# A change to a kernel

A Trainium2 kernel in raw Bass. Each change is traced through the code before it is run; then its result is given, and at the end why.

## The inputs

From the reference program:

~~~python
D_MODEL = 1024
BATCH = 1
SEQ = 256
DEPTH = 1
HEAD_DIM = 64
SWA_HEADS = 4
SWA_KV_HEADS = 2
SWA_WINDOW = 128
SWA_BLOCK = 128
MOBA_HEADS = 4
MOBA_BLOCK = 256
MOBA_TOPK = 3
MOBA_QCHUNK = 64
DN_HEADS = 4
DN_HEAD_DIM = 128
DN_CONV = 4
DN_CHUNK = 64
D_FF = 2816
FFN_CONV = 3
NORM_EPS = 1e-6
NEG_INF = -1e30
SWA_Q = SWA_HEADS * HEAD_DIM
SWA_KV = SWA_KV_HEADS * HEAD_DIM
MOBA_W = MOBA_HEADS * HEAD_DIM
DN_W = DN_HEADS * DN_HEAD_DIM
MIX_WIDTH = SWA_Q + MOBA_W + DN_W
IN_SPLIT_SIZES = (SWA_Q, SWA_KV, SWA_KV, MOBA_W, MOBA_W, MOBA_W, 3 * DN_W, DN_W, DN_HEADS, DN_HEADS)
IN_WIDTH = SWA_Q + 2 * SWA_KV + 3 * MOBA_W + 4 * DN_W + 2 * DN_HEADS
N_META = 16
CHUNK = 128
PAD = CHUNK - N_META
CONF_WIDTH = D_MODEL
CONF_KERNEL = 31
SSM_INNER = 2 * D_MODEL
SSM_HEAD_DIM = 64
SSM_HEADS = SSM_INNER // SSM_HEAD_DIM
SSM_GROUPS = 4
SSM_STATE = 128
SSM_CONV = 7
XBC_WIDTH = SSM_INNER + 2 * SSM_GROUPS * SSM_STATE
N_BRANCHES = 2
N_EXPERTS = 16
CAPACITY_FACTOR = 2
def setup_inputs(seed=0):
    out = dict(first_inputs(seed))
    for name, value in second_inputs(seed + 1).items():
        if name != "x":
            out[name + "_2"] = value
    return out
def setup_inputs(seed=0):
    import zlib
    import numpy as np
    out = dict(_drawn_inputs(seed))
    spreads = {}
    factors = {'ffn_conv_b': 2.843,
     'w_norm_mix_2': 4.709,
     'b_conf_dw_2': 5.786,
     'conf_ln_g_2': 8.0,
     'conf_ln_b_2': 8.0,
     'b_ssm_conv_2': 5.005,
     'ssm_d_2': 8.0,
     'w_ssm_norm_2': 6.922,
     'w_norm_ffn_2': 6.382,
     'w_norm_final_2': 2.951}
    for name, (base, spread) in spreads.items():
        noise = np.random.default_rng([zlib.crc32(name.encode()), seed]).standard_normal(out[name].shape)
        drawn = base * np.exp(spread * noise) if base else spread * noise
        out[name] = __import__('jax').numpy.asarray(drawn.astype(out[name].dtype))
    for name, factor in factors.items():
        out[name] = (out[name] * factor).astype(out[name].dtype)
    return out
~~~

## The kernel

This version passes the check below. Parts that the changes do not touch are left out, as marked.

~~~python
from contextlib import ExitStack
import concourse.bass as bass
from concourse import mybir
F32 = mybir.dt.float32
ALU = mybir.AluOpType
ACT = mybir.ActivationFunctionType
AX = mybir.AxisListType.X
P = 128
S = 256
META = 16
T = META + S
D = 1024
DC = D // P
# ... lines 14 to 17 left out
NH = 8
# ... lines 19 to 21 left out
SH = 32
SG = 4
# ... lines 24 to 29 left out
TOK = [(0, META), (META, P), (META + P, P)]
# ... lines 31 to 37 left out
_n = 0
for _name, _rows in PAR_ROWS:
# ... lines 40 to 46 stand in the diff
    PANELS[_name] = _n
    _n += _count
PANELS_N = _n
# ... lines 50 to 62 stand in the diff
             "aff_turned": ("PX_done", 12), "c0_ready": ("rn_sum", 4), "cb_done": ("bB_done", 2),
             "centred": ("ba_copied", 1), "conf_conv": ("ba_ready", 1), "conf_ready": ("bd_ready", 2),
             "conv6": ("conv_ready", 1), "csig_ready": ("expG_read", 1), "dt_copied": ("gate_w", 1),
             "dt_done": ("ba_done", 1), "dt_exp": ("exps_ready", 2), "dt_ln": ("ez_ready", 1),
             "dt_neg": ("heads_copied", 2), "dt_w": ("kb_ready", 2), "dta_ready": ("mixed_ready", 1),
# ... lines 68 to 72 left out
             "lg_copied": ("scores_read", 2), "lg_done": ("heads_done", 2), "lg_exp": ("raw1_ready", 1),
             "lg_shifted": ("shifted", 2), "ln_ready": ("silu_ready", 2), "m_ready": ("BT_ready", 14),
# ... lines 75 to 86 stand in the diff
        after = {name: count for name, (_, count) in CONTINUES.items()}
        def ev(name):
            name = CONTINUES[name][0] if name in CONTINUES else name
            if name not in events:
                events[name] = ctx.enter_context(nc.semaphore(name))
            return events[name]
        arena = ctx.enter_context(nc.sbuf_tensor("arena", [P, 53000], F32))
# ... lines 94 to 107 left out
        G = [psum[:, 4 + b, :] for b in range(4)]
        hT = cut(DC, T)
        ident, m_gt, m_lt = cut(P), cut(P), cut(P)
        m_le, one_row, m_ge = cut(P), cut(META + P), cut(P)
        ones = one_row[:, 0:P]
        mask_f = arena[:, top[0] - 3 * P - META:top[0] - P - META]
        mask_b = arena[:, top[0] - 2 * P - META:top[0]]
        par = cut(PAR_N)
        esmall = cut(64)
# ... lines 117 to 124 stand in the diff
        def pcol(name, i=0):
            return par[:, PAR[name] + i:PAR[name] + i + 1]
        def pdyn(name, i):
            return par[:, bass.ds(i + PAR[name], 1)]
        uT = cut(DC, T)
# ... lines 130 to 141 left out
        bias = cut(NH, S)
# ... lines 143 to 187 left out
        cc = cut(DC, T)
        raw_cf = cut(16, T)
        gts = raw_cf
        zT = cut(16, T)
        xraw = [cut(6, T + 6) for _ in range(2)]
        gq = [cut(6, T) for _ in range(2)]
# ... lines 194 to 196 left out
        m_f2 = cut(8, P)
        m_b2 = cut(8, T)
# ... lines 199 to 203 left out
        mask_f0, mask_b0, d16 = cut(T), cut(META), cut(META)
# ... lines 205 to 208 left out
        dts = cut(3, 2 * SH)
        rrow = cut(T)
        rep16 = cut(8, META)
        ssum = cut(T)
        assert top[0] <= 53000
# ... lines 214 to 225 stand in the diff
        six = sq.rearrange("p a b -> p (a b)")[:, 0:6 * T].rearrange("p (a b) -> p a b", a=6)
        scr = nc.dram_tensor("scr", [4, 2, 8, T], F32).ap()
# ... lines 228 to 389 left out
        def _(pe):
# ... lines 391 to 422 left out
            def sum_parts(bank, src, chunks, width):
                for c in range(chunks):
                    ins = mm(bank[:, 0:width], ones, src[:, c, 0:width], start=c == 0, stop=c == chunks - 1)
                return ins
# ... lines 427 to 444 left out
            for qb in range(2):
# ... lines 446 to 463 left out
                nt = NH * (qb + 1)
# ... lines 465 to 555 left out
            pe.wait_ge(ev("u_copied"), 1)
# ... lines 557 to 559 left out
            ins.then_inc(ev("st1_done"), 1)
# ... lines 561 to 564 left out
            pe.wait_ge(ev("st1_copied"), 1)
            pe.wait_ge(ev("wT_copied"), 1)
# ... lines 567 to 577 left out
            for b in range(2):
                mm(use(2 + b, "ro_ln", b + 1), ones, sq_dn[:, b * 512:(b + 1) * 512],
                   start=True, stop=True).then_inc(ev("ro_sum"), 1)
            pe.wait_ge(ev("mixed_ready"), 1)
            dense_panels(4, lambda c: mixed[:, c, :], S)
            for norm in range(2):
                pe.wait_ge(ev("sq_ready"), 4 + norm)
                sum_parts(use(norm, "rs_ready", 2 + norm), sq, DC, S).then_inc(ev("sum_ready"), 1)
# ... lines 586 to 603 left out
            sum_parts(use(2, "rs_ready", 4), sq, DC, S).then_inc(ev("sum_ready"), 1)
            pe.wait_ge(ev("sq_ready"), 7)
            sum_parts(use(0, "rs_ready", 5), sq, DC, T).then_inc(ev("sum_ready"), 1)
# ... lines 607 to 616 stand in the diff
                pe.wait_ge(slot_loaded[k], 16 * (m + 1))
                pe.wait_ge(copied[k], m)
# ... lines 619 to 624 left out
            def mid_panels(kinds):
                for kind, _ in kinds:
                    if kind == "out":
                        pe.wait_ge(ev("conf_ready"), after["conf_ready"] + 1)
# ... lines 629 to 656 stand in the diff
                    mm(bank[:, 0:T], flat(sel[:, 8 * g:8 * g + 8, :]), rrow[0:64, :], start=True, stop=True)
                    mm(bank[:, T:T + n0], flat(sel[:, 32 + 8 * g:40 + 8 * g, :]), rrow[0:64, 0:n0], start=True,
                       stop=True).then_inc(ev("meta_done"), 1)
            def ssm_turn(g):
                q = gq[g % 2]
                pe.wait_ge(ev("g6_ready"), after["g6_ready"] + g + 1)
                if g == 0:
                    pe.wait_ge(ev("w0_ready"), after["w0_ready"] + SG)
                for ck, at in ((0, L1), (1, L2)):
                    for b in range(4):
                        ins = nc.tensor.transpose(G[ck][:, b * P:(b + 1) * P], q[:, b, at], ident)
                    ins.then_inc(ev("xt_done"), 1)
                pe.wait_ge(ev("x0_ready"), after["x0_ready"] + g + 1)
                for b in range(4):
                    ins = mm(G[2][:, b * P:(b + 1) * P], x0rep[:, b, :], ident, start=True, stop=True)
                ins.then_inc(ev("xt_done"), 1)
            def ssm_cb(g):
                q = gq[g % 2]
                for ck, lhs in enumerate((q[:, 4, L1], q[:, 4, L2], x0rep[:, 4, :])):
                    pe.wait_ge(ev("x_ready"), after["x_ready"] + 3 * g + ck + 1)
                    ins = mm(G[ck][:, 0:T], lhs, q[:, 5, :], start=True, stop=True)
                ins.then_inc(ev("cb_done"), 1)
            def ssm_y(g):
                pe.wait_ge(ev("m_ready"), after["m_ready"] + g + 1)
                for b in range(4):
# ... lines 682 to 688 left out
                    mm(bank[:, 0:n0], xb[:, 0, b * P:(b + 1) * P], m_b0, start=False, stop=False, skip_group_check=True)
                    ins = mm(bank[:, 0:T], xf[:, 0, b * P:(b + 1) * P], m_f0, start=False, stop=True, skip_group_check=True)
# ... lines 691 to 697 stand in the diff
                into = pair[(base + g) % 2]
                pe.wait_ge(slot_loaded[k], 16 * (n[0] // 2 + 1))
                if j == 0:
                    pe.wait_ge(copied[(base + g) % 2], (base + g) // 2 + (g // 2))
                pe.wait_ge(ev("yn_ready"), 2 * j + 2)
                for b in range(2):
                    for c in range(DC):
                        ins = mm(into[:, b, 0:T], slot8[k][:, c, b * P:(b + 1) * P], zT[:, 8 * j + c, :],
# ... lines 706 to 719 stand in the diff
                    pe.wait_ge(ev("conf_conv"), after["conf_conv"] + 1)
# ... lines 721 to 728 stand in the diff
                    mid_panels(MID_B[g][0:2])
                    if g == 1:
# ... lines 731 to 738 stand in the diff
                    ssm_sum(3)
            for i in range(5, 8):
                out_half(i)
# ... lines 742 to 760 left out
            for q in range(6):
                ck, half = q // 2, q % 2
                t0, nt = TOK[ck]
# ... lines 764 to 784 left out
            def gather(x):
                for c in range(DC):
                    bank = G[2 * (c % 2)]
                    at = x * DC + c
                    if at >= 2:
                        pe.wait_ge(ev("xg_ready"), after["xg_ready"] + at - 1)
# ... lines 791 to 853 left out
        def _(act):
# ... lines 855 to 875 left out
            def sigmoid_ln(tmp, x, name):
                A(tmp, x, ACT.Abs)
                act.drain()
                A(tmp, tmp, ACT.Exp, scale=-1.0)
                act.drain()
                A(tmp, tmp, ACT.Ln, bias=ones[0:tmp.shape[0], 0:1]).then_inc(ev(name + "_ln"), 1)
# ... lines 882 to 945 left out
            for ck, dst in ((0, vn0), (1, vn1)):
                act.wait_ge(ev("u_done"), ck + 1)
                A(dst.rearrange("p a b -> p (a b)"), G[ck], ACT.Copy).then_inc(ev("u_copied"), 1)
            act.wait_ge(ev("wT_done"), 1)
            A(wT.rearrange("p a b -> p (a b)"), G[2], ACT.Copy).then_inc(ev("wT_copied"), 1)
            act.wait_ge(ev("st1_done"), 1)
            A(st1.rearrange("p a b -> p (a b)"), G[3], ACT.Copy).then_inc(ev("st1_copied"), 1)
            for ck in range(2):
# ... lines 954 to 956 left out
                A(oT[:, :, ck * P:(ck + 1) * P], G[ck].rearrange("p (a b) -> p a b", a=4), ACT.Copy).then_inc(ev("o_copied"), 1)
            act.drain()
            A(sq_dn[:, 0:1024], oT.rearrange("p a b -> p (a b)"), ACT.Square).then_inc(ev("sq_ready"), 1)
# ... lines 960 to 962 left out
            for b in range(2):
                act.wait_ge(ev("ro_sum"), b + 1)
                A(ro[:, b * 512:(b + 1) * 512], G[2 + b], ACT.Ln, scale=1.0 / P, bias=eps_t).then_inc(ev("ro_ln"), 1)
            act.drain()
            A(ro, ro, ACT.Exp, scale=-0.5).then_inc(ev("ro_ready"), 1)
# ... lines 968 to 970 left out
            A(sq[:, :, 0:S], mT, ACT.Square).then_inc(ev("sq_ready"), 1)
            norm_scale(2, 0, S)
            act.wait_ge(ev("res_ready"), 1)
            A(sq[:, :, 0:S], hT[:, :, META:T], ACT.Square).then_inc(ev("sq_ready"), 1)
            norm_scale(3, 1, S)
            base = n[0]
            with act.Fori(0, 11) as i:
                for j in range(2):
                    k, m = (base + j) % 2, (base + j) // 2
                    act.wait_ge(panel_done[k], i + (m + 1))
                    A(raw_ff[:, bass.ds(i * 2 + FB * j, 2), 2:2 + S], pair[k][:, :, 0:S], ACT.Copy).then_inc(copied[k], 1)
# ... lines 982 to 985 left out
            with act.Fori(0, 4) as i:
# ... lines 987 to 992 left out
                A(fT[:, bass.ds(i * 2, 2), :], pair[base % 2][:, :, 0:S], ACT.Copy).then_inc(copied[(base + 1) % 2], 1)
            n[0] += 8
            act.drain()
            A(sq[:, :, 0:S], fT, ACT.Square).then_inc(ev("sq_ready"), 1)
            norm_scale(4, 2, S)
            act.wait_ge(ev("h1_ready"), 1)
# ... lines 999 to 1005 stand in the diff
                act.wait_ge(panel_done[k], m + 1)
                A(d, pair[k][:, :, 0:T], ACT.Copy).then_inc(copied[k], 1)
                n[0] += 1
            def copy_mid(kinds):
                for kind, j in kinds:
                    if kind == "xbc":
                        g, b = j // 3, 2 * (j % 3)
                        copy_panel(xraw[g % 2][:, b:b + 2, 3:3 + T])
                    else:
                        copy_panel({"conf": raw_cf, "z": zT, "gate": gts, "out": bcf}[kind][:, 2 * j:2 * j + 2, :])
            def first_taps(g):
                act.drain()
                for b, blk in enumerate((4 * g, 4 * g + 1, 4 * g + 2, 4 * g + 3, g + 16, g + 20)):
                    ins = A(gq[g % 2][:, b, :], xraw[g % 2][:, b, 0:T], ACT.Identity, scale=pcol("ssm_w", blk),
                            bias=pcol("ssm_b", blk))
                ins.then_inc(ev("tap_ready"), 1)
# ... lines 1022 to 1028 left out
            def arg_exp(tmp, name, count, done):
                act.wait_ge(ev(name + "_arg"), count)
                A(tmp, tmp, ACT.Exp).then_inc(ev(done), 1)
            def load_rows(g):
                act.dma_start(flat(rbc.rearrange("p a b c -> p a (b c)")),
                              scr[g].rearrange("(o a) b c -> o (a b c)", o=1).to_broadcast([P, 2 * 8 * T])).then_inc(ev("rbc_loaded"), 16)
            def cross_decays(g):
                act.wait_ge(ev("g6_ready"), after["g6_ready"] + g + 1)
                A(x0rep.rearrange("p b (r s) -> p b r s", r=8),
                  gq[g % 2][:, 0:5, 0:META].unsqueeze(2).to_broadcast([P, 5, 8, META]), ACT.Copy).then_inc(ev("x0_ready"), 1)
# ... lines 1039 to 1043 left out
                for h in range(8):
                    A(m_b2[:, h, 0:META + P], rbc[:, 1, h, 0:META + P], ACT.Exp,
                      bias=nct[:, 1, 32 + 8 * g + h:33 + 8 * g + h])
            def own_decays(g):
# ... lines 1048 to 1051 left out
                A(m_f2, m_f2, ACT.Exp).then_inc(ev("w_done"), 1)
                if g < 3:
                    act.wait_ge(ev("w_done"), after["w_done"] + g + 1)
                    load_rows(g + 1)
            def z_ln(g):
# ... lines 1057 to 1086 stand in the diff
                A(w0[:, g, 0:META], w0[:, g, 0:META], ACT.Exp).then_inc(ev("w0_ready"), 1)
# ... lines 1088 to 1099 stand in the diff
                if g == 3:
                    z_ln(3)
                own_decays(g)
                if g == 3:
                    sigmoid_ln(gate_t, gts[:, 0:DC, :], "gates")
                    act.wait_ge(ev("z_arg"), 4)
                    A(zt_last, zt_last, ACT.Exp).then_inc(ev("z_exp"), 1)
                    act.wait_ge(ev("gates_arg"), 1)
                    A(gts[:, 0:DC, :], gate_t, ACT.Exp).then_inc(ev("gsig_ready"), 1)
# ... lines 1109 to 1111 left out
                else:
# ... lines 1113 to 1119 left out
                    act.wait_ge(ev("y_done"), after["y_done"] + 4 * g + 4)
                    z_ln(g)
                    if g == 1:
                        act.wait_ge(ev("centred"), after["centred"] + 1)
                        A(conf_t, cc, ACT.Square).then_inc(ev("sq_ready"), 1)
# ... lines 1125 to 1131 left out
                    act.wait_ge(ev("conv6"), after["conv6"] + g + 2)
# ... lines 1133 to 1136 left out
                    if g == 1:
                        act.wait_ge(ev("conf_scaled"), 1)
                        for c in range(DC):
                            A(cc[:, c, :], cc[:, c, :], ACT.Identity, bias=pcol("ln_b", c))
                        act.drain()
                    arg_exp(six, "group", g + 2, "sig6")
                    if g == 1:
                        sigmoid_ln(conf_t, cc, "conf")
# ... lines 1145 to 1153 stand in the diff
            act.wait_ge(ev("ssum_ready"), 1)
            A(rs[:, 0:T], ssum, ACT.Ln, scale=1.0 / (2 * D), bias=eps_t)
            act.drain()
            A(rs[:, 0:T], rs[:, 0:T], ACT.Exp, scale=-0.5).then_inc(ev("rs_ready"), 1)
            for i in range(4):
                act.wait_ge(ev("hpart_ready"), i + 1)
                A(sq[:, 2 * i:2 * i + 2, :], hT[:, 2 * i:2 * i + 2, :], ACT.Square).then_inc(ev("hsq_ready"), 1)
            norm_scale(7, 1, T)
            act.dma_start(wfin, a["w_norm_final_2"].rearrange("(a n) -> a n", a=1).to_broadcast([P, D])).then_inc(ev("wfin_loaded"), 16)
            act.wait_ge(ev("hn_turned"), after["hn_turned"] + 2)
            for q in range(6):
                nt = TOK[q // 2][1]
                act.wait_ge(ev("hn_turned"), after["hn_turned"] + q + 1)
                A(hn_tok[0:nt, q // 2, (q % 2) * 512:(q % 2 + 1) * 512], G[2 + q % 2][0:nt, :], ACT.Copy).then_inc(ev("hn_tok_copied"), 1)
                if q == 1:
                    act.wait_ge(ev("lg_shifted"), after["lg_shifted"] + 1)
                    A(lg, lg, ACT.Exp).then_inc(ev("lg_exp"), 1)
            def copy_gathered(x):
                for c in range(DC):
                    act.wait_ge(ev("gathered"), after["gathered"] + x * DC + c + 1)
                    A(xg[:, c, x * HALF:(x + 1) * HALF], G[2 * (c % 2)][:, 0:HALF], ACT.Copy).then_inc(ev("xg_ready"), 1)
            copy_gathered(0)
            def expert(e, first=False):
# ... lines 1177 to 1184 left out
                A(otT[0:CAP, :], G[1][0:CAP, 0:S], ACT.Copy).then_inc(ev("ot_copied"), 1)
                for x in range(2):
                    act.wait_ge(ev("h_turned"), e * 2 + x + 1)
                    A(hx[:, 8 * x:8 * x + 8, :].rearrange("p a b -> p (a b)"), G[3 - 2 * x][:, 0:8 * CAP],
                      ACT.Copy).then_inc(ev("hx_copied"), 1)
# ... lines 1190 to 1203 left out
            A(ss[:, 0:2], ss[:, 0:2], ACT.Exp, scale=-0.5).then_inc(ev("rfin_ready"), 1)
        @block.vector
        def _(dve):
            v = nc.vector
            TS, TT, STT, CP = v.tensor_scalar, v.tensor_tensor, v.scalar_tensor_tensor, v.tensor_copy
            MUL, ADD, SUB, MAX = ALU.mult, ALU.add, ALU.subtract, ALU.max
            def sigmoid_arg(tmp, x, name, count=1):
                dve.wait_ge(ev(name + "_ln"), count)
                STT(tmp, x, 0.0, tmp, ALU.min, SUB).then_inc(ev(name + "_arg"), 1)
# ... lines 1213 to 1355 left out
            for lv in range(7):
                for ck in range(2):
# ... lines 1358 to 1363 left out
                    TT(XT[ck], XT[ck], g3(2 * ck + 1), SUB).then_inc(ev("XT_ready"), 1)
                dve.drain()
            dve.wait_ge(ev("u_copied"), 2)
            dve.wait_ge(ev("ws_done"), 1)
            TT(vn1, vn1, G[2].rearrange("p (a b) -> p a b", a=4), SUB).then_inc(ev("vn1_ready"), 1)
# ... lines 1369 to 1372 left out
            dve.wait_ge(ev("ro_ready"), 1)
# ... lines 1374 to 1381 left out
            residual(mT, "mix_post", META, S).then_inc(ev("res_ready"), 1)
            dve.wait_ge(ev("rs_ready"), 3)
            dve.drain()
            normed(lambda c: uT[:, c, 0:S], lambda c: hT[:, c, META:T], "ffn_pre", S).then_inc(ev("u_ready"), 1)
# ... lines 1386 to 1414 left out
            residual(fT, "ffn_post", META, S).then_inc(ev("h1_ready"), 1)
            dve.wait_ge(ev("rs_ready"), 5)
# ... lines 1417 to 1452 stand in the diff
            def conv6(g, taps):
                for tap in taps:
                    for b, blk in enumerate((4 * g, 4 * g + 1, 4 * g + 2, 4 * g + 3, g + 16, g + 20)):
                        STT(gq[g % 2][:, b, :], xraw[g % 2][:, b, tap:tap + T], pcol("ssm_w", blk + 24 * tap),
                            gq[g % 2][:, b, :], MUL, ADD)
# ... lines 1458 to 1464 left out
            def glu(x):
                return raw_cf[:, 8 * x:8 * x + 8, :].rearrange("p (c h) t -> p c h t", h=2)
            def glu_mul(x):
                dve.wait_ge(ev("glu_exp"), after["glu_exp"] + x + 1)
                TT(cpad[:, 4 * x:4 * x + 4, 15:15 + T], glu(x)[:, :, 0, :], glu_t, MUL).then_inc(ev("cpad_ready"), 1)
            def silu(g):
                dve.wait_ge(ev("sig6"), after["sig6"] + g + 1)
# ... lines 1472 to 1485 stand in the diff
                    TT(t16[:, 0, :], bank[:, 0:n0], d16, MUL)
                    TT(t16[:, 1, :], bank[:, T:T + n0], d16, MUL)
                    dve.drain()
                    v.tensor_reduce(c0[:, 2 * g:2 * g + 2], t16, AX, ADD)
# ... lines 1490 to 1493 left out
                    STT(w0[:, g, 0:n0], bank[:, 0:n0], c0[:, 2 * g:2 * g + 1], tb0, SUB, ALU.min).then_inc(ev("c0_ready"), 1)
                    dve.drain()
            def scaled(dst, bank, ck, off):
                wt = dts[:, ck, off:off + 8].unsqueeze(2).to_broadcast([P, 8, 64])
                return TT(dst[:, ck, :].rearrange("p (h c) -> p h c", h=8), bank.rearrange("p (h c) -> p h c", h=8), wt, MUL)
# ... lines 1499 to 1510 stand in the diff
                    scaled(xb, G[at], ck, 32 + 8 * g).then_inc(ev("x_ready"), 1)
                dve.wait_ge(ev("cb_done"), after["cb_done"] + g + 1)
                TT(cb_f1, G[0][:, n0:T], mask_f, MUL)
                TT(cb_b1, G[0][:, 0:n0 + P], mask_b[:, P:], MUL)
                TT(cb_f2, G[1][:, L2], m_le, MUL)
# ... lines 1516 to 1522 stand in the diff
                TT(m_f2, rbc[:, 0, :, L2], col(1, 0, P), SUB)
                TT(m_b2[:, :, L2], rbc[:, 1, :, L2], col(1, 32, P), SUB)
                dve.drain()
                TT(m_f1[:, :, 0:P], m_f1[:, :, 0:P], m_b1[:, :, n0:n0 + P], ALU.min).then_inc(ev("e_ready"), 1)
                TT(m_f2, m_f2, m_b2[:, :, L2], ALU.min).then_inc(ev("e_ready"), 1)
            def ssm_m(g):
                TT(m_f0, w0[:, g, :], cb_f0, MUL)
                TT(m_b0, w0[:, g, 0:n0], cb_b0, MUL)
                dve.wait_ge(ev("w_done"), after["w_done"] + g + 1)
# ... lines 1532 to 1540 left out
            def ssm_out(g):
                for b in range(4):
                    dve.wait_ge(ev("y_done"), after["y_done"] + 4 * g + b + 1)
                    STT(gq[g % 2][:, b, :], gq[g % 2][:, b, :], d_col[:, 4 * g + b:4 * g + b + 1], G[b][:, 0:T], MUL,
                        ADD).then_inc(ev("y_read"), 1)
            def z_silu(g, tmp):
                zg = zT[:, 4 * g:4 * g + 4, :]
                dve.wait_ge(ev("z_exp"), after["z_exp"] + g + 1)
                TT(zg, zg, tmp, MUL)
            def gated(g):
                zg = zT[:, 4 * g:4 * g + 4, :]
                dve.drain()
                TT(zg, zg, gq[g % 2][:, 0:4, :], MUL).then_inc(ev("yz_ready"), 1)
            dve.wait_ge(ev("pads_ready"), after["pads_ready"] + 1)
            dve.wait_ge(ev("tap_ready"), after["tap_ready"] + 1)
# ... lines 1556 to 1564 stand in the diff
                if g < 2:
                    conf_taps(g)
# ... lines 1567 to 1577 left out
                if g == 1:
                    dve.wait_ge(ev("mean_done"), after["mean_done"] + 1)
                    TS(rs[:, 0:T], G[3][:, 0:T], 1.0 / D, None, MUL).then_inc(ev("mean_read"), 1)
                    dve.drain()
                    TT(cc, cc, rs[:, 0:T].unsqueeze(1).to_broadcast([P, DC, T]), SUB).then_inc(ev("centred"), 1)
                dve.wait_ge(ev("tap_ready"), after["tap_ready"] + g + 2)
# ... lines 1584 to 1587 left out
                dve.nop().then_inc(ev("conv6"), 1)
# ... lines 1589 to 1592 left out
                if g == 1:
                    dve.wait_ge(ev("rs_ready"), 6)
                    dve.drain()
                    normed(lambda c: cc[:, c, :], lambda c: cc[:, c, :], "ln_g", T).then_inc(ev("conf_scaled"), 1)
# ... lines 1597 to 1600 left out
                if g == 1:
                    sigmoid_arg(conf_t, cc, "conf")
                    dve.wait_ge(ev("csig_ready"), after["csig_ready"] + 1)
                    TT(cc, cc, conf_t, MUL).then_inc(ev("conf_ready"), 1)
# ... lines 1605 to 1607 left out
            dve.wait_ge(ev("ssum_done"), after["ssum_done"] + SG)
            TT(ssum, ssum, G[3][:, 0:T], ADD).then_inc(ev("ssum_ready"), 1)
# ... lines 1610 to 1691 left out
            with dve.Fori(0, E) as e:
# ... lines 1693 to 1703 left out
                dve.wait_ge(ev("scattered"), after["scattered"] + e + 1)
                TT(hacc.rearrange("p a b -> p (a b)"), hacc.rearrange("p a b -> p (a b)"),
                   psum[:, 0:4, :].rearrange("p a b -> p (a b)"), ADD).then_inc(ev("acc_done"), 1)
# ... lines 1707 to 1713 left out
def blocks_of(w, first, last):
    import numpy as np
    w = np.asarray(w)[:, first:last]
    rows, cols = w.shape
    v = w.reshape(rows // P, P, cols // PW, PW).transpose(2, 1, 0, 3)
    return v.reshape(cols // PW, P, (rows // P) * PW)
def laid_out(inputs):
# ... lines 1721 to 1723 left out
    w2 = f["w_in_2"][0]
# ... lines 1725 to 1727 left out
    xbc = [block(4096 + P * b) for g in range(SG) for b in (4 * g, 4 * g + 1, 4 * g + 2, 4 * g + 3, 16 + g, 20 + g)]
    conf = [block(h * D + P * c) for c in range(DC) for h in range(2)]
# ... lines 1730 to 1736 left out
        np.stack([middle[kind][j] for kind, j in MID]),
        np.stack([out_parts[h][g] for g, h in SSM_OUT]), blocks_of(f["w_out_2"][0], 0, D)])
# ... lines 1739 to 1748 left out
    par = np.concatenate([f[src[name]].reshape(rows, P) for name, rows in PAR_ROWS]).T
    by_part = lambda w: w.reshape(DC, P, w.shape[1]).transpose(1, 0, 2).reshape(P, DC * w.shape[1])
    rows = lambda v: np.broadcast_to(v.reshape(1, -1), (P, v.size))
# ... lines 1752 to 1759 stand in the diff
            "experts": np.concatenate([gate_up, down], 1), "par_cols": par, "early_cols": early,
            "late_cols": late, "x_cols": x_cols, "w_norm_final_2": f["w_norm_final_2"]}
def kernel(**inputs):
    import numpy as np
# ... lines 1764 to 1775 left out
~~~

## The check

Each version is built for the chip and then run in the instruction-level simulator with its race detector on. The run must end, and the outputs must be finite and agree with the reference within bounds. A version can fail by a data race, a semaphore race, a deadlock, NaN or inf, wrong values, a read of memory that it has not written, or a refusal by the build. The simulator fills memory that was never written with NaN and refuses most reads of bytes that still belong to an earlier tile.

## Change 1, to the kernel above

~~~diff
--- before.py
+++ after.py
@@ -40,7 +40,7 @@
     PAR[_name] = _n
     _n += _rows
 PAR_N = _n
-LATE_N = 784
+LATE_N = 658
 PANELS = {}
 _n = 0
 for _name, _count in [("w_in", 13), ("w_out", 4), ("w_up", 22), ("mid", 40), ("ssm_out", 8), ("w_out_2", 4)]:
@@ -50,13 +50,13 @@
 def _run(kind, first, last):
     return [(kind, j) for j in range(first, last)]
 MID_OPEN = _run("xbc", 0, 3) + _run("conf", 0, 4)
-MID_A = [_run("z", 0, 2) + _run("xbc", 3, 6) + _run("conf", 4, 8),
-         _run("xbc", 6, 9) + _run("gate", 1, 4) + _run("z", 4, 6) + _run("gate", 4, 5),
+MID_A = [_run("z", 0, 2) + _run("xbc", 3, 6) + _run("conf", 4, 8) + _run("z", 2, 3),
+         _run("xbc", 6, 9) + _run("gate", 3, 8) + _run("z", 4, 6),
          _run("out", 0, 3),
-         _run("gate", 7, 8)]
-MID_B = [_run("z", 2, 4) + _run("gate", 0, 1),
+         []]
+MID_B = [_run("z", 3, 4) + _run("gate", 0, 3),
          _run("xbc", 9, 12) + _run("z", 6, 8),
-         _run("out", 3, 4) + _run("gate", 5, 7)]
+         _run("out", 3, 4)]
 MID = MID_OPEN + MID_A[0] + MID_B[0] + MID_A[1] + MID_B[1] + MID_A[2] + MID_B[2] + MID_A[3]
 SSM_OUT = [(0, 0), (1, 0), (0, 1), (1, 1), (2, 0), (2, 1), (3, 0), (3, 1)]
 CONTINUES = {"acc_done": ("LT_ready", 2), "affT_copied": ("XT_ready", 14), "aff_ready": ("X_ready", 12),
@@ -75,12 +75,11 @@
              "mean_done": ("kk_done", 2), "mean_read": ("vn1_ready", 1), "merged_ready": ("vtok_ready", 2),
              "oh_ready": ("oh_ready", 0), "oh_turned": ("kq_done", 2), "pads_ready": ("ffn_pad", 1),
              "pos_turned": ("o_done", 2), "rfin_ready": ("rn_ready", 1), "row_exp": ("ro_ln", 2),
-             "rows_copied": ("wT_copied", 1), "rows_done": ("st1_done", 1), "scattered": ("scattered", 0),
-             "sig6": ("ro_ready", 1), "ssum_done": ("probsT_done", 6), "tap_ready": ("tok_copied", 4),
-             "w0_ready": ("st1_copied", 1), "w_done": ("dec_read", 2), "x0_ready": ("Y_copied", 14),
-             "x_ready": ("PT_done", 14), "xg_ready": ("u_copied", 2), "xt_done": ("ro_sum", 2),
-             "y_done": ("scores_done", 2), "y_read": ("ex12_ready", 2), "ysq_ready": ("aT_ready", 2),
-             "z_exp": ("gate_ln", 1)}
+             "rows_ready": ("st1_done", 1), "scattered": ("scattered", 0), "sig6": ("ro_ready", 1),
+             "ssum_done": ("probsT_done", 6), "tap_ready": ("tok_copied", 4), "w0_ready": ("st1_copied", 1),
+             "w_done": ("dec_read", 2), "x0_ready": ("Y_copied", 14), "x_ready": ("PT_done", 14),
+             "xg_ready": ("u_copied", 2), "xt_done": ("ro_sum", 2), "y_done": ("scores_done", 2),
+             "y_read": ("ex12_ready", 2), "ysq_ready": ("aT_ready", 2), "z_exp": ("gate_ln", 1)}
 def two_blocks(nc, a, out):
     with ExitStack() as ctx:
         events = {}
@@ -117,8 +116,8 @@
         late = cut(LATE_N)
         w_dt = late[:, 0:512].rearrange("p (c n) -> p c n", c=DC)
         w_r = late[:, 512:640].rearrange("p (c n) -> p c n", c=DC)
-        row_dt, row_al = late[:, 640:704], late[:, 704:768]
-        d_col = late[:, 768:784]
+        dt_col, al_col = late[0:64, 640:641], late[0:64, 641:642]
+        d_col = late[:, 642:658]
         slots_iota = cut(CAP)
         dense = [cut(11 * PW) for _ in range(2)]
         base_all = top[0]
@@ -214,12 +213,11 @@
         flat = lambda ap: ap.rearrange("p a b -> p (a b)")
         x0rep = flat(m_b1)[:, 0:5 * P].rearrange("p (a b) -> p a b", a=5)
         zt = flat(m_f1)[:, 0:4 * T].rearrange("p (a b) -> p a b", a=4)
-        sqb = zt
         conf_t = m_b2
-        glu_t = flat(m_b2)[:, 0:4 * T].rearrange("p (a b) -> p a b", a=4)
+        glu_t = cc[:, 4:8, :]
         sel = flat(m_f1)[0:64, 0:64 * META].rearrange("p (a b) -> p a b", a=64)
-        spare = flat(m_f2)
-        dtx, dte, dtw, dta, ndta = [spare[:, 192 * k:192 * (k + 1)].rearrange("p (a b) -> p a b", a=3) for k in range(5)]
+        dtx, dte, dtw, dta, dtr, eq, full_row = [m_b2[0:64, k, :] for k in range(7)]
+        dtrep = flat(m_f2)[0:64, 0:P].rearrange("p (r s) -> p r s", r=8)
         zt_last = flat(xraw[0])[:, 0:4 * T].rearrange("p (a b) -> p a b", a=4)
         gate_t = sq
         mo = cc
@@ -607,10 +605,8 @@
             pe.wait_ge(ev("u_ready"), 3)
             pe.wait_ge(ev("small_loaded"), 16)
             bank = use(1, "dt_copied", 1)
-            for ck, (t0, nt) in enumerate(TOK):
-                for c in range(DC):
-                    ins = mm(bank[0:nt, ck * 64:(ck + 1) * 64], uT[:, c, t0:t0 + nt], w_dt[:, c, :],
-                             start=c == 0, stop=c == DC - 1)
+            for c in range(DC):
+                ins = mm(bank[0:64, 0:T], w_dt[:, c, :], uT[:, c, :], start=c == 0, stop=c == DC - 1)
             ins.then_inc(ev("dt_done"), 1)
             def panel(src):
                 k, m = n[0] % 2, n[0] // 2
@@ -629,28 +625,18 @@
                     panel(cc if kind == "out" else uT)
             n0 = META
             L1, L2 = slice(META, META + P), slice(META + P, T)
-            def decay_rows():
-                pe.wait_ge(ev("dta_ready"), after["dta_ready"] + 1)
-                f, b = G[0][0:64, :], G[1][0:64, :]
-                mm(f[:, L2], dta[:, 2, :], m_le, start=True, stop=True)
-                mm(f[:, L1], ndta[:, 1, :], m_gt, start=True, stop=True)
-                mm(f[:, 0:n0], ndta[:, 1, :], ones[:, 0:n0], start=True, stop=False)
-                mm(f[:, 0:n0], ndta[0:n0, 0, :], m_gt[0:n0, 0:n0], start=False, stop=True)
-                mm(b[:, L2], ndta[:, 2, :], m_lt, start=True, stop=True)
-                mm(b[:, L1], dta[:, 1, :], m_ge, start=True, stop=True)
-                mm(b[:, 0:n0], dta[:, 1, :], ones[:, 0:n0], start=True, stop=False)
-                mm(b[:, 0:n0], dta[0:n0, 0, :], m_ge[0:n0, 0:n0], start=False, stop=True).then_inc(ev("rows_done"), 1)
             def meta_rows():
-                pe.wait_ge(ev("rows_copied"), after["rows_copied"] + 2)
+                pe.wait_ge(ev("rows_ready"), after["rows_ready"] + 1)
                 nc.tensor.transpose(G[2][:, 0:64], rrow[0:64, L1], ident[0:64, 0:64])
                 nc.tensor.transpose(G[2][:, 64:128], rrow[0:64, L2], ident[0:64, 0:64])
+                nc.tensor.transpose(G[2][:, 128:192], dtr[:, L1], ident[0:64, 0:64])
+                nc.tensor.transpose(G[2][:, 192:256], dtr[:, L2], ident[0:64, 0:64])
+                pe.wait_ge(ev("rep_ready"), 2)
+                mm(G[2][:, 256:320], flat(dtrep), ident[0:64, 0:64], start=True, stop=True)
                 r16 = flat(rep16)[0:n0, :]
-                pe.wait_ge(ev("rep_ready"), 1)
-                mm(G[2][:, 128:192], r16, dts[0:n0, 0, :], start=True, stop=True)
-                mm(G[2][:, 192:192 + n0], r16, m_le[0:n0, 0:n0], start=True, stop=True)
-                mm(G[2][:, 192 + n0:192 + 2 * n0], r16, m_ge[0:n0, 0:n0], start=True, stop=True)
-                mm(G[2][:, 192 + 2 * n0:192 + 3 * n0], r16, ident[0:n0, 0:n0], start=True,
-                   stop=True).then_inc(ev("cols_done"), 1)
+                for k, m in enumerate((m_le, m_ge, ident)):
+                    ins = mm(G[2][:, 320 + k * n0:320 + (k + 1) * n0], r16, m[0:n0, 0:n0], start=True, stop=True)
+                ins.then_inc(ev("cols_done"), 1)
                 for g, bank in enumerate((G[0], G[1], G[3], G[2])):
                     if g == 3:
                         pe.wait_ge(ev("cols_copied"), 1)
@@ -691,7 +677,7 @@
                     ins.then_inc(ev("y_done"), 1)
             def ssm_sum(g):
                 pe.wait_ge(ev("ysq_ready"), after["ysq_ready"] + g + 1)
-                sum_parts(G[3], sqb, 4, T).then_inc(ev("ssum_done"), 1)
+                sum_parts(G[3], gq[g % 2], 4, T).then_inc(ev("ssum_done"), 1)
             def out_half(i):
                 g, j = SSM_OUT[i]
                 k = n[0] % 2
@@ -706,14 +692,18 @@
                                  start=j == 0 and c == 0, stop=j == 1 and c == DC - 1)
                 ins.then_inc(panel_done[k], 1)
                 n[0] += 1
-            mid_panels(MID_OPEN[0:5])
-            decay_rows()
-            mid_panels(MID_OPEN[5:6])
+            mid_panels(MID_OPEN[0:3])
             meta_rows()
-            mid_panels(MID_OPEN[6:])
+            mid_panels(MID_OPEN[3:])
             for g in range(SG):
                 ssm_turn(g)
-                mid_panels(MID_A[g][0:1])
+                if g == 3:
+                    base = n[0]
+                    out_half(0)
+                else:
+                    mid_panels(MID_A[g][0:1])
+                if g in (1, 3):
+                    ssm_sum(g - 1)
                 ssm_cb(g)
                 mid_panels(MID_A[g][1:])
                 if g == 1:
@@ -721,8 +711,6 @@
                     sum_parts(G[3], cc, DC, T).then_inc(ev("mean_done"), 1)
                     pe.wait_ge(ev("mean_read"), after["mean_read"] + 1)
                 if g == 3:
-                    base = n[0]
-                    out_half(0)
                     out_half(1)
                 ssm_y(g)
                 if g < 3:
@@ -731,8 +719,10 @@
                         pe.wait_ge(ev("sq_ready"), 8)
                         pe.wait_ge(ev("y_read"), after["y_read"] + 8)
                         sum_parts(G[0], conf_t, DC, T).then_inc(ev("sum_ready"), 1)
-                    ssm_sum(g)
-                    mid_panels(MID_B[g][2:])
+                    mid_panels(MID_B[g][2:4])
+                    if g == 1:
+                        ssm_sum(1)
+                    mid_panels(MID_B[g][4:])
             for i in range(2, 5):
                 out_half(i)
                 if i == 2:
@@ -999,7 +989,7 @@
             A(sq, hT, ACT.Square).then_inc(ev("sq_ready"), 1)
             norm_scale(5, 0, T)
             act.wait_ge(ev("small_loaded"), 16)
-            A(row_al, row_al, ACT.Exp).then_inc(ev("row_exp"), 1)
+            A(al_col, al_col, ACT.Exp).then_inc(ev("row_exp"), 1)
             act.wait_ge(ev("pads_ready"), after["pads_ready"] + 1)
             def copy_panel(d):
                 k, m = n[0] % 2, n[0] // 2
@@ -1057,30 +1047,34 @@
                 sigmoid_ln(zt if g < 3 else zt_last, zT[:, 4 * g:4 * g + 4, :], "z")
             def squares(g):
                 act.wait_ge(ev("yz_ready"), g + 1)
-                A(sqb, zT[:, 4 * g:4 * g + 4, :], ACT.Square).then_inc(ev("ysq_ready"), 1)
+                A(gq[g % 2][:, 0:4, :], zT[:, 4 * g:4 * g + 4, :], ACT.Square).then_inc(ev("ysq_ready"), 1)
                 act.drain()
                 for c in range(4 * g, 4 * g + 4):
                     ins = A(zT[:, c, :], zT[:, c, :], ACT.Copy, scale=pcol("ssm_norm", c))
                 ins.then_inc(ev("yn_ready"), 1)
             A(rep16[0:META, :, :], ident[0:META, 0:META].unsqueeze(1).to_broadcast([META, 8, META]), ACT.Copy)
             A(sel, ident[0:64, 0:64].unsqueeze(2).to_broadcast([64, 64, META]), ACT.Copy).then_inc(ev("rep_ready"), 1)
+            act.wait_ge(ev("dt_done"), after["dt_done"] + 1)
+            A(dtx, G[1][0:64, 0:T], ACT.Identity, bias=dt_col).then_inc(ev("dt_copied"), 1)
             act.wait_ge(ev("dt_neg"), after["dt_neg"] + 1)
             A(dte, dte, ACT.Exp).then_inc(ev("dt_exp"), 1)
-            copy_mid(MID_OPEN[0:1])
             act.wait_ge(ev("dt_w"), after["dt_w"] + 1)
             A(dtw, dtw, ACT.Ln).then_inc(ev("dt_ln"), 1)
-            copy_mid(MID_OPEN[1:3])
-            first_taps(0)
-            copy_mid(MID_OPEN[3:5])
-            act.wait_ge(ev("rows_done"), after["rows_done"] + 1)
-            A(rrow[0:32, :], G[0][0:32, 0:T], ACT.Copy).then_inc(ev("rows_copied"), 1)
-            A(rrow[32:64, :], G[1][32:64, 0:T], ACT.Copy).then_inc(ev("rows_copied"), 1)
-            act.wait_ge(ev("rows_copied"), after["rows_copied"] + 2)
+            copy_mid(MID_OPEN[0:2])
+            act.wait_ge(ev("dtr_ready"), 1)
+            A(dtrep, dtr[:, 0:META].unsqueeze(1).to_broadcast([64, 8, META]), ACT.Copy).then_inc(ev("rep_ready"), 1)
+            act.wait_ge(ev("rows_ready"), after["rows_ready"] + 1)
             for x in range(2):
                 act.dma_start(scr[:, x], rrow[32 * x:32 * x + 32, :]).then_inc(ev("scr_done"), 16)
-            copy_mid(MID_OPEN[5:6])
+            copy_mid(MID_OPEN[2:3])
+            first_taps(0)
             act.wait_ge(ev("scr_done"), 32)
             load_rows(0)
+            copy_mid(MID_OPEN[3:5])
+            act.wait_ge(ev("conv6"), after["conv6"] + 1)
+            sigmoid_ln(six, gq[0], "group")
+            copy_mid(MID_OPEN[5:6])
+            arg_exp(six, "group", 1, "sig6")
             for g, bank in enumerate((G[0], G[1], G[3], G[2])):
                 act.wait_ge(ev("c0_ready"), after["c0_ready"] + g + 1)
                 A(w0[:, g, META:T], bank[:, META:T], ACT.Exp, bias=nc0[:, g:g + 1])
@@ -1088,12 +1082,10 @@
             copy_mid(MID_OPEN[6:7])
             act.drain()
             sigmoid_ln(glu_t, glu_gate(0), "glu")
-            act.wait_ge(ev("conv6"), after["conv6"] + 1)
-            sigmoid_ln(six, gq[0], "group")
-            arg_exp(glu_t, "glu", 1, "glu_exp")
-            arg_exp(six, "group", 1, "sig6")
             for g in range(SG):
                 cross_decays(g)
+                if g == 0:
+                    arg_exp(glu_t, "glu", 1, "glu_exp")
                 copy_mid(MID_A[g][0:2])
                 if g < 2:
                     conf_first_taps(g)
@@ -1145,9 +1137,9 @@
                     copy_mid(MID_B[g][2:3])
                     if g == 1:
                         copy_mid(MID_B[g][3:4])
-                        first_taps(3)
                         arg_exp(conf_t, "conf", 1, "csig_ready")
                         copy_mid(MID_B[g][4:])
+                        first_taps(3)
             squares(3)
             act.wait_ge(ev("gates_arg"), 2)
             A(gts[:, DC:2 * DC, :], gate_t, ACT.Exp).then_inc(ev("gsig_ready"), 1)
@@ -1417,36 +1409,34 @@
             dve.drain()
             normed(lambda c: uT[:, c, :], lambda c: hT[:, c, :], "mix2", T).then_inc(ev("u_ready"), 1)
             dve.wait_ge(ev("small_loaded"), 16)
+            v.memset(full_row, 1.0)
             dve.wait_ge(ev("row_exp"), after["row_exp"] + 1)
-            v.memset(dtx, 0.0)
-            dve.drain()
-            dve.wait_ge(ev("dt_done"), after["dt_done"] + 1)
-            for ck, (t0, nt) in enumerate(TOK):
-                ins = TT(dtx[0:nt, ck, :], G[1][0:nt, ck * 64:(ck + 1) * 64], row_dt[0:nt, :], ADD)
-            ins.then_inc(ev("dt_copied"), 1)
-            dve.drain()
+            dve.wait_ge(ev("dt_copied"), after["dt_copied"] + 1)
             STT(dte, dtx, -1.0, dtx, MUL, ALU.min).then_inc(ev("dt_neg"), 1)
             dve.wait_ge(ev("dt_exp"), after["dt_exp"] + 1)
             TS(dtw, dte, 1.0, None, ADD)
             dve.drain()
             TS(dta, dtw, 1.0, None, SUB)
             dve.drain()
-            TS(dts, dta, 0.0, None, ALU.is_equal).then_inc(ev("dt_w"), 1)
-            dve.drain()
-            TT(dta, dta, dts, ADD)
+            TS(eq, dta, 0.0, None, ALU.is_equal).then_inc(ev("dt_w"), 1)
+            dve.drain()
+            TT(dta, dta, eq, ADD)
             dve.drain()
             v.reciprocal(dta, dta)
             dve.wait_ge(ev("dt_ln"), after["dt_ln"] + 1)
-            TT(dtw, dtw, dts, ADD)
+            TT(dtw, dtw, eq, ADD)
             dve.drain()
             TT(dtw, dtw, dta, MUL)
             dve.drain()
             TT(dtw, dtw, dte, MUL)
             dve.drain()
-            STT(dts, dtx, 0.0, dtw, MAX, ADD)
-            dve.drain()
-            TT(ndta, dts, row_al.unsqueeze(1).to_broadcast([P, 3, 64]), MUL)
-            STT(dta, dts, -1.0, row_al.unsqueeze(1).to_broadcast([P, 3, 64]), MUL, MUL).then_inc(ev("dta_ready"), 1)
+            STT(dtr, dtx, 0.0, dtw, MAX, ADD).then_inc(ev("dtr_ready"), 1)
+            dve.drain()
+            TS(dta, dtr, al_col, -1.0, MUL, MUL)
+            dve.drain()
+            v.tensor_tensor_scan(rrow[0:64, :], full_row, dta, 0.0, MUL, ADD)
+            dve.drain()
+            TT(rrow[32:64, :], dta[32:64, :], rrow[32:64, :], SUB).then_inc(ev("rows_ready"), 1)
             bank_of = (G[0], G[1], G[3], G[2])
             n0 = META
             L1, L2 = slice(META, META + P), slice(META + P, T)
@@ -1472,14 +1462,15 @@
                 TT(gq[g % 2], gq[g % 2], six, MUL).then_inc(ev("g6_ready"), 1)
             def meta_tables():
                 dve.wait_ge(ev("cols_done"), 1)
-                TT(dts[:, 0, :].rearrange("p (a b) -> p a b", a=8), G[2][:, 128:192].rearrange("p (a b) -> p a b", a=8),
+                CP(dts[:, 1:3, :], G[2][:, 128:256].rearrange("p (a b) -> p a b", a=2))
+                TT(dts[:, 0, :].rearrange("p (a b) -> p a b", a=8), G[2][:, 256:320].rearrange("p (a b) -> p a b", a=8),
                    mask8.unsqueeze(1).to_broadcast([P, 8, 8]), MUL)
                 cols = G[2][:, 0:128].rearrange("p (a b) -> p a b", a=2)
                 CP(ct, cols)
                 TS(nct, cols, -1.0, None, MUL)
-                CP(mask_f0[:, 0:n0], G[2][:, 192:192 + n0])
-                CP(mask_b0, G[2][:, 192 + n0:192 + 2 * n0])
-                CP(d16, G[2][:, 192 + 2 * n0:192 + 3 * n0]).then_inc(ev("cols_copied"), 1)
+                CP(mask_f0[:, 0:n0], G[2][:, 320:320 + n0])
+                CP(mask_b0, G[2][:, 320 + n0:320 + 2 * n0])
+                CP(d16, G[2][:, 320 + 2 * n0:320 + 3 * n0]).then_inc(ev("cols_copied"), 1)
                 dve.drain()
                 for g, bank in enumerate(bank_of):
                     dve.wait_ge(ev("meta_done"), g + 1)
@@ -1499,12 +1490,6 @@
             def over(row, width):
                 return row.unsqueeze(1).to_broadcast([P, 8, width])
             def ssm_in(g):
-                if g:
-                    dve.wait_ge(ev("ssum_done"), after["ssum_done"] + g)
-                    if g == 1:
-                        CP(ssum, G[3][:, 0:T])
-                    else:
-                        TT(ssum, ssum, G[3][:, 0:T], ADD)
                 for at, ck in enumerate((1, 2, 0)):
                     dve.wait_ge(ev("xt_done"), after["xt_done"] + 3 * g + at + 1)
                     scaled(xf, G[at], ck, 8 * g)
@@ -1516,7 +1501,16 @@
                 TT(cb_b2, G[1][:, 0:T], mask_b, MUL)
                 TT(cb_f0, G[2][:, 0:T], mask_f0, MUL)
                 TT(cb_b0, G[2][:, 0:n0], mask_b0, MUL)
+                if g:
+                    dve.wait_ge(ev("ssum_done"), after["ssum_done"] + g)
+                    if g == 1:
+                        CP(ssum, G[3][:, 0:T])
+                    else:
+                        TT(ssum, ssum, G[3][:, 0:T], ADD)
                 dve.wait_ge(ev("rbc_loaded"), 16 * (g + 1))
+                if g == 0:
+                    sigmoid_arg(glu_t, glu(0)[:, :, 1, :], "glu", 1)
+                    glu_mul(0)
                 col = lambda ck, off, width: ct[:, ck, off + 8 * g:off + 8 * g + 8].unsqueeze(2).to_broadcast([P, 8, width])
                 TT(m_f1[:, :, 0:P], rbc[:, 0, :, L1], col(0, 0, P), SUB)
                 TT(m_b1, rbc[:, 1, :, 0:n0 + P], col(0, 32, n0 + P), SUB)
@@ -1556,9 +1550,7 @@
             conv6(0, range(1, 7))
             dve.nop().then_inc(ev("conv6"), 1)
             meta_tables()
-            sigmoid_arg(glu_t, glu(0)[:, :, 1, :], "glu", 1)
             sigmoid_arg(six, gq[0], "group", 1)
-            glu_mul(0)
             silu(0)
             for g in range(SG):
                 ssm_in(g)
@@ -1752,8 +1744,9 @@
     early = np.concatenate([by_part(f["w_in"][0][:, 3328:3336]), rows(f["swa_sinks"]), rows(f["dn_a_log"]),
                             rows(f["dn_dt_bias"]), np.zeros((P, 52), np.float32)], 1)
     d_skip = np.repeat(f["ssm_d_2"].reshape(16, 2).T, 64, 0)
-    late = np.concatenate([by_part(w2[:, 7168:7232]), by_part(f["w_router_2"][0]), rows(f["ssm_dt_bias_2"]),
-                           rows(f["ssm_a_log_2"]), d_skip], 1)
+    column = lambda v: np.concatenate([v.reshape(64, 1), np.zeros((64, 1), np.float32)])
+    late = np.concatenate([by_part(w2[:, 7168:7232]), by_part(f["w_router_2"][0]), column(f["ssm_dt_bias_2"]),
+                           column(f["ssm_a_log_2"]), d_skip], 1)
     tokens = np.concatenate([f["meta_tokens_2"], f["x"][0]]).T
     x_cols = tokens.reshape(DC, P, T).transpose(1, 0, 2).reshape(P, DC * T)
     return {"panels": panels, "down_panels": np.stack(down_parts, 1).reshape(8, P, 11 * PW),
~~~

### Trace

1. The diff, in order.
- `LATE_N` 784 → 658: `late` shrinks.
- `MID_A` and `MID_B` are regrouped. `CONTINUES` loses `rows_copied` and `rows_done` and gains `rows_ready` on `st1_done`.
- `dt_col`, `al_col` and `d_col` are columns of `late`.
- `glu_t` moves to `cc[:, 4:8]`; the dt temporaries move to `m_b2[0:64, k]`; `dtrep` lies in `m_f2`; `sqb` is dropped.
- PE: dt is projected as [64, T] into G[1]. `decay_rows` is dropped, `meta_rows` is enlarged in G[2], `ssm_sum` reads `gq`, and the panel and sum order changes.
- ACT: dt bias, `dtrep`, DMAs of `rrow`, squares into `gq`, `first_taps(3)` moved later.
- DVE: a scan fills `rrow`; `meta_tables` gets new columns; the `ssum` reads move after the `cb` reads; GLU moves into `ssm_in(0)`.
- Host: `column` pads the 64 values to 128 rows.

2. `late` width. 512 + 128 + 1 + 1 + 16 = 658, and `d_col` is `642:658`. The host concatenates 8·64, 8·16, 1, 1 and 16 columns, also 658. It closes.

3. Decay values. Does the scan replace the triangular matmuls? Old forward rows were inclusive sums with their origin at the end of chunk 1; new rows are inclusive sums from token 0. Old backward rows were a constant minus exclusive sums; `TT(rrow[32:64, :], dta[32:64, :], rrow[32:64, :], SUB)` gives minus the exclusive sum. The printed consumers subtract a column from a row (`rbc - col`, bank minus `c0`), so the constant cancels. `TS(dta, dtr, al_col, -1.0, MUL, MUL)` keeps the sign. Both SBUF inputs of the TT start at partition 32. Drains stand between the dependent operations. It closes.

4. G[2] in `meta_rows`: columns 0–128 for `rrow`, 128–256 for `dtr`, 256–320 for the replicated meta dt, 320–368 for three 16-column masks. That is 368 of 512 fp32, and `meta_tables` reads the same ranges. `flat(dtrep)` has K = 64 and M = 128 and is matched with a 64-row identity. Its writer increments `rep_ready` to 2, and the PE waits for 2. It closes.

5. New `ssum` order. PE sums are issued as 0 (g = 1, before cb), 1 (end of g = 1), 2 (g = 3), 3. DVE waits `ssum_done + g` for g = 1, 2, 3 after the cb wait. Each count exists by then, and `ssm_y(g)` rewrites G[3] only after `m_ready`, which DVE issues later than the `ssum` read. It closes.

6. Panel totals. OPEN 7; A is 10, 10, 3, 0; B is 4, 5, 1. The sum is 40, as `("mid", 40)` demands. xbc 0–11, conf 0–7, z 0–7, gate 0–7 and out 0–3 each appear once. PE issues OPEN as 3 + 4, A as `[0:1]` and `[1:]`, and B as `[0:2]`, `[2:4]`, `[4:]`, so it produces all 40.

7. Does ACT copy all 40? OPEN is cut as `0:2`, `2:3`, `3:5`, `5:6`, `6:7`, which is complete. For B the printed tail is `copy_mid(MID_B[g][2:3])`, then only under `if g == 1:` come `copy_mid(MID_B[g][3:4])` and `copy_mid(MID_B[g][4:])`. Old `MID_B[0]` had three entries, so `[2:3]` ended it. New `MID_B[0]` is z3, gate0, gate1, gate2: four entries, and entry 3 has no copy when g = 0. Could a left-out line make it? Copies go in order of `n[0]`, so it would have to follow `[2:3]` of g = 0. After that the printed text goes to the next trip: `cross_decays(g)`, `copy_mid(MID_A[g][0:2])`. The unseen lines of `cross_decays` lie among its decay exps. The unseen A slices must cover the longer A lists; that cannot be confirmed, but it does not supply a `MID_B[0][3]` copy.

8. Effect on the handshake. Let X be the first mid panel index. PE makes index X+20 for gate2 (7 + 10 + 3 entries before it). ACT's next call, meant for xbc6, still has `n[0]` = X+20 and copies gate2's result into `xraw[0]`. From there every ACT call takes the panel before its own. A panel waits `pe.wait_ge(copied[k], m)`, meaning the copy of index two lower. A lag of one is survivable for a while: at g = 2, A2[2] needs index A2[0], which ACT's A2[1] call supplies, and B2[0] needs A2[1], which ACT's A2[2] call supplies. The values are already wrong from xbc6 on.

9. The end of the count. ACT makes at most 39 copies, indices X to X+38. At g = 3 PE sets `base` = X+40. The passing code's parity is unchanged, since the total is still 40. `out_half(0)` has j = 0 and g = 0 and waits `copied[base % 2]` ≥ `base // 2`: this needs index X+38, which is present. `out_half(1)` is (1, 0) and waits `copied[(base + 1) % 2]` ≥ `(base + 1) // 2`: with even `base` that needs index X+39, which no ACT call has copied. If the base were odd, the group offset still demands every earlier copy of that bank.

10. Can a later copy release it? PE stops before `ssm_y(3)`, so the g = 3 `y_done` increments never come. DVE's `ssm_out(3)` waits for them, and so `yz_ready` stays at 3. ACT's `squares(3)` waits `yz_ready` for 4, so ACT cannot reach any later copy. `MID_A[3]` is empty, so ACT's slices for g = 3 copy nothing. PE, DVE and ACT wait on each other in a closed ring.

11. A side effect of the lag. `first_taps(3)` rewrites `gq[1]`, while PE's `ssm_sum(1)` reads it. The intended order is the copy of B1[4], whose panel follows the sum. With the lag, that call waits only for panel B1[3], issued before `ssm_sum(1)`. So ACT's write and PE's read are ordered by nothing printed. The sum is short and follows at once, so actual overlap depends on timing; a detector that works by ordering could still report it earlier.

12. `glu_t` in `cc[:, 4:8]`: `glu_mul(0)` and its exp come in trip 0. The body of `conf_first_taps` and the second GLU call are left out, so nothing is claimed about them.

13. Weighing. The arithmetic, column layout and G[3] handling close. The uncopied fourth entry of `MID_B[0]` shifts the data and leaves `copied` one short, which stops PE at `out_half(1)` on every schedule. The unordered `gq[1]` access is the rival report, and wrong values would never be compared. The forecast is a hang.

Verdict before the run: it deadlocks (chance of passing: 7 in 100).

### Result

The version failed with a data race.

~~~text
RaceCondition: Single-core race (core 0)
WRITE(arena) without proper synchronization with prior op READ(arena) which is PE instruction #1878, but this WRITE is only synchronized with PE instructions through #1877.
Prior Instruction I-2155 :  PE Matmult wait:S[aT_ready]>=4 out=[dt.float32@psum_set+3584:[[4096, 128], [1, 272]]] in=[dt.float32@arena_set+33229:[[53000, 128], [1, 272]], dt.float32@arena_set+2688:[[53000, 128], [1, 128]]] start_tensor_calc=True stop_tensor_calc=False tile_size=(128, 128) tile_position=(0, 0) 
Current Instruction I-5606 : ACT Activation out=[dt.float32@arena_set+33229:[[53000, 128], [1, 272]]] in=[dt.float32@arena_set+29929:[[53000, 128], [1, 272]], dt.float32@arena_set+3677:[[53000, 128], [1, 1]], dt.float32@arena_set+3509:[[53000, 128], [1, 1]], 0] func=ActivationFunctionType.Identity 
~~~

## Trying a fix

Steps 7 and 11 found this. `aT_ready`>=4 marks PE matmul #1878 as the start of `ssm_sum(1)`, reading `gq[1]` at 33229; ACT's write there is `first_taps(3)`. Coverage only through #1877 matches the one-panel lag from the uncopied `MID_B[0][3]`, which needs its copy.

~~~diff
--- before.py
+++ after.py
@@ -1135,7 +1135,6 @@
                     if g == 1:
                         sigmoid_ln(conf_t, cc, "conf")
-                    copy_mid(MID_B[g][2:3])
+                    copy_mid(MID_B[g][2:4])
                     if g == 1:
-                        copy_mid(MID_B[g][3:4])
                         arg_exp(conf_t, "conf", 1, "csig_ready")
                         copy_mid(MID_B[g][4:])
~~~

The slice `[2:4]` copies gate2 at g = 0, keeps both copies at g = 1 and adds none at g = 2. The `[4:]` copy then waits for the panel issued after `ssm_sum(1)`, which orders `first_taps(3)`, and the 40th copy releases `out_half(1)`. Gate2 overwrites only `raw_cf[:, 4:6]`, part of the first GLU half, already consumed by `glu_mul(0)`. The left-out A slices and the reordered tail, not yet reached by a run, carry the remaining risk. Chance of passing: 80 in 100.

The patched version passed the check.

The race is gone and the check passes, which bears out the missing copy; the patched version was not run on a chip. The patch cures the fault: it restores one panel copy and gives up no part of the change. No other printed place needs mending. That `glu_mul(0)` is ordered before the gate2 copy is likely, but it rests partly on left-out lines.

## Why change 1 failed

The rule comes from the message: a write must be ordered after the earlier read of the same bytes. Before the change `sum_parts` read `sqb`, which lay in `zt`, so `first_taps(3)` did not touch its operand, and the three entries of `MID_B[0]` ended with the slice `[2:3]`.

A chip would be harmed. The Trainium skill's architecture page says that engines synchronize only through semaphores. The overlap depends on timing, but by the code gate2 and every panel copied after it also land in the wrong place (not run).

The trace in hindsight. Steps 7, 8 and 11 reached the cause and the reported pair. Step 13 went wrong by ranking `out_half(1)` first, as the stop "on every schedule", and treating the `gq[1]` access as a rival.

It assumed that a race needing real overlap is less certain than a hang. Step 11 itself had noted that a detector working by ordering could report it earlier. The printed order settles it: `first_taps(3)` sits under `if g == 1:`, while `out_half(1)` belongs to g = 3. Step 8 had argued that the engines survive a lag of one for a while, and the run did reach `first_taps(3)`, so the missing order is met two trips before the hang.

Step 9 left odd `base` vague. The recount gives the same need for either parity: `out_half(0)` needs index X+38 and `out_half(1)` needs X+39. The hang stays an argument from code (not run). The patched version supplies the fortieth copy, so it has neither this hang nor the lag.

To carry over. When panel lists shared by a producer and a consumer are regrouped, check that the consumer's slices cover every entry in each trip, then recheck each buffer reuse that was ordered only by one of those copies. Rank an unordered pair by where it stands in program order, not by its chance of overlapping.
